# A change to a kernel

A Trainium2 kernel in raw Bass. Each change is traced through the code before it is run; then its result is given, and at the end why.

## The inputs

From the reference program:

~~~python
D_MODEL = 1024
BATCH = 1
SEQ = 256
DEPTH = 2
HEAD_DIM = 64
NSA_HEADS = 8
NSA_KV_HEADS = 2
NSA_GROUP = NSA_HEADS // NSA_KV_HEADS
MOBA_HEADS = 8
MIX_WIDTH = (NSA_HEADS + MOBA_HEADS) * HEAD_DIM
ROT_DIM = HEAD_DIM // 4
ROPE_THETA = 500000.0
CMP_LEN = 32
CMP_STRIDE = 16
CMP_HIDDEN = 256
SLC_BLOCK = 64
SLC_TOPN = 16
WINDOW = 512
MOBA_BLOCK = 256
MOBA_TOPK = 3
Q_BLOCK = 128
SLC_CHUNK = 128
MOBA_CHUNK = 32
D_FF = 2816
EPS = 1e-6
NEG = -1e30
FORCE_BONUS = 1e4
NSA_Q_COLS = NSA_HEADS * HEAD_DIM
NSA_KV_COLS = 3 * 2 * NSA_KV_HEADS * HEAD_DIM
NSA_GATE_COLS = NSA_HEADS * 3
MOBA_COLS = 3 * MOBA_HEADS * HEAD_DIM
IN_COLS = NSA_Q_COLS + NSA_KV_COLS + NSA_GATE_COLS + MOBA_COLS
RW_HEADS = 8
RW_HEAD_DIM = 64
RW_WIDTH = RW_HEADS * RW_HEAD_DIM
RW_DECAY_RANK = 64
RW_ICLR_RANK = 64
RW_GATE_RANK = 128
RW_COLS = 3 * RW_WIDTH + RW_DECAY_RANK + RW_ICLR_RANK + RW_GATE_RANK
RW_GN_EPS = 64e-5
RET_HEADS = 4
RET_QK_DIM = 64
RET_V_DIM = 128
RET_CHUNK = 128
def setup_inputs(seed=0):
    out = dict(first_inputs(seed))
    for name, value in second_inputs(seed + 1).items():
        if name != "x":
            out[name + "_2"] = value
    return out
def setup_inputs(seed=0):
    import zlib
    import numpy as np
    out = dict(_drawn_inputs(seed))
    spreads = {}
    factors = {'norm_ffn1': 3.579,
     'norm_mix': 4.318,
     'pos_ck': 8.0,
     'norm_ffn2': 4.128,
     'rw_w_up_2': 8.0,
     'rw_a0_2': 6.018,
     'rw_k_k_2': 4.867,
     'rw_k_a_2': 4.236,
     'rw_lnx_g_2': 5.402,
     'rw_lnx_b_2': 8.0,
     'sg_ln_g_2': 6.443,
     'sg_ln_b_2': 23.897,
     'ffn_conv_b_2': 4.942,
     'sg_b_2': 3.03}
    for name, (base, spread) in spreads.items():
        noise = np.random.default_rng([zlib.crc32(name.encode()), seed]).standard_normal(out[name].shape)
        drawn = base * np.exp(spread * noise) if base else spread * noise
        out[name] = __import__('jax').numpy.asarray(drawn.astype(out[name].dtype))
    for name, factor in factors.items():
        out[name] = (out[name] * factor).astype(out[name].dtype)
    return out
~~~

## The kernel

This version passes the check below. Parts that the changes do not touch are left out, as marked.

~~~python
from collections import Counter
from contextlib import ExitStack
import concourse.bass as bass
import numpy as np
from concourse import mybir
F32 = mybir.dt.float32
ALU = mybir.AluOpType
ACT = mybir.ActivationFunctionType
AX = mybir.AxisListType.X
P = 128
D = 1024
KT = D // P
S = 256
NT = S // P
DEPTH = 2
D_FF = 2816
# ... lines 17 to 19 left out
NH = 8
# ... lines 21 to 32 left out
FF_W = 2 * P
N_CHUNK = D_FF // FF_W
# ... lines 35 to 37 left out
    half = ROT // 2
# ... lines 39 to 65 left out
def plain(ap):
    return ap.bitcast(F32)
def matmul3(pe, out, lhs, rhs, start, stop):
    pe.matmul(out, lhs[0], rhs[0], start=start, stop=False)
    pe.matmul(out, lhs[0], rhs[1], start=False, stop=False)
    return pe.matmul(out, lhs[1], rhs[0], start=False, stop=stop)
def matmul_halves(pe, out, lhs, rhs, **kind):
    for rows in (slice(0, DH), slice(DH, P)):
        last = pe.matmul(out[rows], lhs[:, rows], rhs, **kind)
    return last
class Chip:
    pass
def load_gain(sp, c, gain, gain_loaded):
    sp.dma_start(c.gain, gain.unsqueeze(0).to_broadcast([P, D])).then_inc(gain_loaded, 16)
# ... lines 80 to 88 stand in the diff
        act.activation(c.h[:, t, cols], c.x[:, t, cols], ACT.Square, accum_out=c.stat[:, n:n + 1]).then_inc(s["sumsq_ready"], 1)
    act.wait_ge(s["sum_ready"], n0["sum_ready"] + t + 1)
    act.activation(c.stat[:, 6 + t:7 + t], c.stat[:, 4 + t:5 + t], ACT.Sqrt, bias=c.eps, scale=1.0 / D
                   ).then_inc(s["root_ready"], 1)
def inverse_root(dve, c, ph, t):
    s, n0 = ph.s, ph.n0
# ... lines 95 to 100 left out
def norm_vector(dve, c, ph, t):
# ... lines 102 to 104 left out
    for half in range(2):
        cols = slice(half * D // 2, (half + 1) * D // 2)
        dve.scalar_tensor_tensor(c.h[:, t, cols], c.x[:, t, cols], c.stat[:, 4 + t:5 + t], c.gain[:, cols],
                                 ALU.mult, ALU.mult).then_inc(ph.s["h_ready"], 1)
def keep_clock(pe, c, n):
# ... lines 110 to 124 stand in the diff
    return {n: stack.enter_context(nc.semaphore(f"{phase}_{n}")) for n in names.split()}
# ... lines 126 to 138 stand in the diff
NORM_COUNTS = dict(sumsq_ready=4, sum_ready=2, root_ready=2, rstd_ready=2, h_ready=4, turned=4, hT_high=4, hT_ready=4)
class Phase:
    prev = nxt = start = final = tables = None
    def __init__(self, nc, phase, names, same_as=None):
        if same_as:
            self.stack, self.s, self.n0 = None, same_as.s, same_as.n0 + same_as.counts
# ... lines 145 to 150 stand in the diff
    nums = [x.num for ph in phases for x in ph.s.values()]
    nc.all_engine_barrier(sems_to_clear=range(min(nums), max(nums) + 1))
    for ph in phases:
        if ph.stack:
            ph.stack.close()
class FfnMemory:
    def __init__(self, at, name, place):
        part = KT * FF_W
        def block(kind, col):
            return at(f"{name}_{kind}_{col}", col, [P, part], F32R if "split" in kind else F32)[:]
        self.hT = at(f"{name}_hT_split", place["hT"], [P, 2, KT, S], F32R)
        self.act = at(f"{name}_act_split", place["act"], [P, 2, 2, 2, S], F32R)
        self.arrived = [[block(f"arrived_gate_up{slot}", col) for col in cols] for slot, cols in enumerate(place["arrived"])]
# ... lines 164 to 168 left out
def blocks(first, *shape):
    width = KT * FF_W
    if not shape:
# ... lines 172 to 181 stand in the diff
    def split(tensor, part, slot):
        return tuple((tensor[slot][lo][part] if part < 2 else tensor[lo][slot]).rearrange(
            "p (k n) -> p k n", k=KT if part < 2 else 2) for lo in range(2))
    w = [[split(mem.parts if part < 2 else mem.down_parts, part, slot) for slot in range(2)] for part in range(3)]
    hT = (hT_parts[:, 0], hT_parts[:, 1])
    act_high, act_low = act_parts[:, 0], act_parts[:, 1]
    acts = c.work[:, 0:4 * S].rearrange("p (s f n) -> p s f n", s=2, f=2)
    if conv is not None:
# ... lines 190 to 200 left out
    def arrived(part, slot):
        return mem.arrived_down if part == 2 else mem.arrived[slot][part]
    def flat(a):
        return a.rearrange("p k n -> p (k n)")
    def sync(sp):
        def load_gu(i, slot, reuse):
            if reuse:
                sp.wait_ge(s["gu_split"], n0["gu_split"] + i * 2 - 2)
# ... lines 209 to 211 left out
        def load_down(i, slot, reuse):
            if reuse:
                sp.wait_ge(s["down_split"], n0["down_split"] + i)
            sp.dma_start(arrived(2, slot), weights[bass.ds(i * (3 * P) + 2 * P, P), :]).then_inc(s["down"], 16)
        def load_taps(i, slot, reuse):
            if conv is not None:
                if reuse:
                    sp.wait_ge(s["act_ready"], n0["act_ready"] + i * 2 - 2)
                sp.dma_start(taps[:, slot], conv[bass.ds(i * P, P), :]).then_inc(taps_loaded[slot], 16)
# ... lines 221 to 245 left out
    def scalar(act):
        def high_part(i, slot, n_loads, reuse, part):
            act.wait_ge(s[gu_loaded[part][slot]], n0[gu_loaded[part][slot]] + n_loads)
            if reuse:
                act.wait_ge(s["hidden_ready"], n0["hidden_ready"] + i * 2 - 2)
            act.activation(flat(w[part][slot][0]), arrived(part, slot), ACT.Copy).then_inc(s["gu_high"], 1)
        def high_gu(i, slot, n_loads, reuse):
            for part in range(2):
                high_part(i, slot, n_loads, reuse, part)
        def high_down(i, slot, reuse):
            act.wait_ge(s["down"], n0["down"] + i * 16 + 16)
# ... lines 257 to 262 stand in the diff
                act.activation(acts[:, slot, f], c.ps[2 * slot + f][:, 0:S], ACT.Silu).then_inc(s["silu_ready"], 1)
        def newest_tap(i, slot, n_loads):
            act.wait_ge(taps_loaded[slot], n_loads)
            for f in range(2):
                act.wait_ge(s["hidden_ready"], n0["hidden_ready"] + i * 2 + f + 1)
# ... lines 268 to 271 left out
        def silu_tapped(i, slot):
            for f in range(2):
                act.wait_ge(s["tapped"], n0["tapped"] + i * 2 + f + 1)
                act.activation(acts[:, slot, f], conv_buf[:, slot, f, 0], ACT.Silu).then_inc(s["silu_ready"], 1)
        def step(i, slot, n_loads, reuse_down):
# ... lines 277 to 280 left out
            else:
# ... lines 282 to 284 left out
                high_gu(i, slot, n_loads, True)
        if ph.prev:
            ph.prev.free_parts(act)
            high_part(0, 0, 16, False, 0)
# ... lines 289 to 302 stand in the diff
            step(i * 2 + LOOP0, 1, i * 16 + 32, True)
            step(i * 2 + LOOP0 + 1, 0, i * 16 + 48, True)
        last_load = 16 * (N_CHUNK // 2)
        if conv is None:
# ... lines 307 to 313 left out
            newest_tap(LAST, 0, last_load + 16)
            silu_tapped(LAST, 0)
    def low_part(dve, i, slot, part):
# ... lines 317 to 325 stand in the diff
            for part in range(2):
                low_part(dve, i, slot, part)
        def low_down(i, slot):
            dve.wait_ge(s["down_high"], n0["down_high"] + i + 1)
            high, low = w[2][slot]
            dve.tensor_tensor(flat(low), arrived(2, slot), plain(flat(high)), ALU.subtract).then_inc(s["down_split"], 1)
        def older_taps(i, slot):
            for f in range(2):
                dve.wait_ge(s["started"], n0["started"] + i * 2 + f + 1)
                for shift in (1, 2):
                    if shift == 2:
                        dve.wait_ge(s["tap_step"], n0["tap_step"] + i * 2 + f + 1)
# ... lines 338 to 341 left out
                    last.then_inc(s["tap_step"] if shift == 1 else s["tapped"], 1)
        def product(i, slot):
            for f in range(2):
                dve.wait_ge(s["silu_ready"], n0["silu_ready"] + i * 2 + f + 1)
                value, out = acts[:, slot, f], act_high[:, slot, f]
                up = c.ps[2 * slot + f][:, S:2 * S] if conv is None else conv_buf[:, slot, f, 1]
                dve.tensor_tensor(value, up, value, ALU.mult).then_inc(s["product_ready"], 1)
                dve.wait_ge(s["product_ready"], n0["product_ready"] + i * 2 + f + 1)
                dve.tensor_copy(out, value).then_inc(s["act_high"], 1)
                dve.wait_ge(s["act_high"], n0["act_high"] + i * 2 + f + 1)
                dve.tensor_tensor(act_low[:, slot, f], value, plain(out), ALU.subtract).then_inc(s["act_ready"], 1)
# ... lines 353 to 362 left out
        def first_gate(f, low_done):
            cols = slice(f * P, (f + 1) * P)
            value = arrived(0, 0).rearrange("p (k n) -> p k n", k=KT)[:, :, cols]
            high, low = (part[:, :, cols] for part in w[0][0])
            dve.tensor_copy(high, value).then_inc(s["first_high"], 1)
# ... lines 368 to 381 stand in the diff
        low_down(0, 0)
        step(2, 0)
        with dve.Fori(0, LOOPS) as i:
            step(i * 2 + LOOP0, 1)
            step(i * 2 + LOOP0 + 1, 0)
        if conv is None:
# ... lines 388 to 395 left out
        if ph.nxt:
            ph.nxt.vector_split(dve)
        for t in range(NT):
            for half in range(2):
                dve.wait_ge(s["bank_done"], n0["bank_done"] + 2 * t + half + 1)
# ... lines 401 to 419 stand in the diff
                    high, low = w[part][slot]
                    for k in range(KT):
                        if first and f == 0 and part == 0 and k in (0, KT // 2):
                            pe.wait_ge(s["hT_ready"], n0["hT_ready"] + (3 if k == 0 else 4))
                        last = matmul3(pe, bank[:, part * S:(part + 1) * S],
                                       (high[:, k, f * P:(f + 1) * P], low[:, k, f * P:(f + 1) * P]),
                                       (hT[0][:, k, :], hT[1][:, k, :]), k == 0, k == KT - 1)
                last.then_inc(s["hidden_ready"], 1)
        def down_bank(slot, f, t, half, start, stop):
            toks, cols = slice(t * P, (t + 1) * P), slice(half * 512, half * 512 + 512)
            return matmul3(pe, acc[t][half][:], (act_high[:, slot, f, toks], act_low[:, slot, f, toks]),
                           tuple(part[:, f, cols] for part in w[2][slot]), start, stop)
        def down(i, slot, first=False):
            pe.wait_ge(s["down_split"], n0["down_split"] + i + 1)
            for f in range(2):
                pe.wait_ge(s["act_ready"], n0["act_ready"] + i * 2 + f + 1)
                for t in range(NT):
# ... lines 437 to 444 stand in the diff
        with pe.Fori(0, LOOPS - 1) as i:
            hidden(i * 2 + LOOP0, 1)
            down(i * 2 + LOOP0 - 1, 0)
            hidden(i * 2 + LOOP0 + 1, 0)
            down(i * 2 + LOOP0, 1)
        hidden(LAST - 1, 1)
        down(LAST - 2, 0)
        hidden(LAST, 0)
        pe.wait_ge(s["down_split"], n0["down_split"] + LAST)
        pe.wait_ge(s["act_ready"], n0["act_ready"] + 2 * LAST)
        for t in range(NT if conv is not None else 1):
# ... lines 456 to 458 left out
        pe.wait_ge(s["down_split"], n0["down_split"] + N_CHUNK)
        pe.wait_ge(s["act_ready"], n0["act_ready"] + 2 * N_CHUNK)
        for half in range(2):
            down_bank(0, 0, 0, half, False, False)
            down_bank(0, 1, 0, half, False, True).then_inc(s["bank_done"], 1)
# ... lines 464 to 469 stand in the diff
        sp.wait_ge(s["h_ready"], n0["h_ready"] + 2 * NT)
    def free_first(sp):
        sp.wait_ge(s["gu_split"], n0["gu_split"] + 2 * N_CHUNK)
    def free_down(sp):
        sp.wait_ge(s["down_split"], n0["down_split"] + N_CHUNK)
    def free_parts(act):
        act.wait_ge(s["hidden_ready"], n0["hidden_ready"] + 2 * N_CHUNK)
    even, odd = 16 * (N_CHUNK - N_CHUNK // 2), 16 * (N_CHUNK // 2)
    ph.counts = Counter(gain_loaded=16, gate0=even, up0=even, gate1=odd, up1=odd, down=16 * N_CHUNK, gu_split=2 * N_CHUNK,
                        down_high=N_CHUNK, down_split=N_CHUNK, down_done=N_CHUNK - 2, bank_done=2 * NT, residual_done=2 * NT,
# ... lines 480 to 490 stand in the diff
class Ring:
    def __init__(self, ph, used, use_counts, arrived, parts):
        self.arrived, self.parts = arrived, parts
        self.s, self.n0, self.used, self.use_counts = ph.s, ph.n0, used, use_counts
    def load(self, sp, n, src):
# ... lines 496 to 498 left out
        sp.dma_start(self.arrived[n % RING][:, 0:width], src).then_inc(self.s[f"unit{n % RING}"], 16)
    def high(self, eng, n, width=UNIT, part=None):
# ... lines 501 to 503 left out
        cols = slice(0, width) if part is None else slice(part * width // 4, (part + 1) * width // 4)
        eng.activation(self.parts[n % RING][0][:, cols], self.arrived[n % RING][:, cols], ACT.Copy
                       ).then_inc(self.s["unit_high"], 4 if part is None else 1)
    def low(self, eng, n, width=UNIT, part=None):
        slot = n % RING
        cols = slice(0, width) if part is None else slice(part * width // 4, (part + 1) * width // 4)
        eng.wait_ge(self.s["unit_high"], self.n0["unit_high"] + 4 * n + (4 if part is None else part + 1))
        last = eng.tensor_tensor(self.parts[slot][1][:, cols], self.arrived[slot][:, cols],
                                 plain(self.parts[slot][0][:, cols]), ALU.subtract)
        if part in (None, 3):
            last.then_inc(self.s["unit_split"], 1)
    def operand(self, n, first, width):
        return tuple(self.parts[n % RING][lo][:, first:first + width] for lo in range(2))
RING_NAMES = " unit0 unit1 unit2 unit_high unit_split"
def both(parts, *index):
    return tuple(parts[(slice(None), lo, *index)] for lo in range(2))
# ... lines 520 to 527 left out
    c.ffn = FfnMemory(at, "ffn", dict(hT=32, act=4128, arrived_down=6176, arrived=(blocks(9200, 2), blocks(23152, 2)),
                                      parts=(blocks(13296, 2, 2), blocks(27248, 2, 2)), down_parts=blocks(35440, 2, 2)))
# ... lines 530 to 578 left out
NSA_COUNTS = dict(gain_loaded=16, unit0=96, unit1=80, unit2=80, pos_loaded=32, wc1_loaded=32, wc2_loaded=64,
# ... lines 580 to 583 left out
                  residual_done=4, projected=23, swapped=14, hid_ready=1, scored=48, kv_ready=1, p_turned=48,
                  cmp_scored=4, added=48, cmp_turned=1, cmp_summed=2, o_turned=4, nsa_out=2, out_ready=4, **NORM_COUNTS)
def nsa_phase(nc, c, gain, w_in, pos, w_c1, w_c2, w_out, same_as=None):
    ph = Phase(nc, "nsa",
                                "gain_loaded pos_loaded wc1_loaded wc2_loaded projected copied swapped sin_done rotated "
                                "kcols_ready pad_ready hid_ready gelu_ready repeated kv_ready kv_copied cmp_scored cmp_masked "
                                "cmp_max_ready cmp_shifted cmp_exp cmp_kept cmp_sum_ready cmp_turned cmp_pT_ready cmp_summed "
                                "scored masked exp_ready p_turned pT_ready added norm_step branch_read nsa_done moba_done o_turned "
                                "oT_high oT_ready nsa_out nsa_added out_ready residual_done" + NORM_NAMES + RING_NAMES, same_as)
    s, n0 = ph.s, ph.n0
# ... lines 594 to 602 left out
    ring = Ring(ph, "projected", [last + 1 for last in last_job] + [N_JOBS + 1], c.units_arrived, c.units_parts)
# ... lines 604 to 617 left out
    low = scratch(NT * 4 * NH)
# ... lines 619 to 632 left out
    def operands(t, b, h):
        if b == 3:
            rows = slice((h % 2) * DH, (h % 2 + 1) * DH)
# ... lines 636 to 670 left out
    def sync(sp):
        prev, before = ph.prev.s, ph.prev.n0
# ... lines 673 to 675 left out
        sp.wait_ge(prev["gu_split"], before["gu_split"] + 2 * N_CHUNK - 2)
        for n in range(N_IN):
            ring.load(sp, n, w_in[:, at:at + width(n)])
            at += width(n)
            if n == RING:
                sp.wait_ge(prev["bank_done"], before["bank_done"] + 2 * NT)
# ... lines 682 to 692 left out
    def gpsimd(pool):
        pool.wait_ge(ph.prev.s["act_ready"], ph.prev.n0["act_ready"] + 2 * N_CHUNK)
        pool.memset(c.hid, 0.0).then_inc(s["pad_ready"], 1)
    def scalar(act):
# ... lines 697 to 712 left out
        def exponent(u):
# ... lines 714 to 718 left out
            act.activation(probs[u % N_PLACES][:, 0:keys], scores[u % 3][:, 0:keys], ACT.Exp, scale=-1.0,
                           bias=low[:, col:col + 1], accum_out=total[:, col:col + 1]).then_inc(s["exp_ready"], 1)
        def copy_probs(u):
# ... lines 722 to 725 left out
            act.activation(probsT[u % N_PLACES][:, 0:keys], turned_place(u), ACT.Copy).then_inc(s["pT_ready"], 1)
        def o_high(n):
            t, ks = o_part(n)
            act.wait_ge(s["o_turned"], n0["o_turned"] + n + 1)
            act.wait_ge(s["projected"], n0["projected"] + N_JOBS)
            act.activation(c.hT_parts[:, 0, ks, t * P:(t + 1) * P], o_bank(n)[:].rearrange("p (k n) -> p k n", k=4),
                           ACT.Copy).then_inc(s["oT_high"], 1)
# ... lines 733 to 764 left out
    def vector(dve):
# ... lines 766 to 786 left out
        def key_columns():
            dve.wait_ge(s["copied"], n0["copied"] + 4)
            dve.wait_ge(s["pos_loaded"], n0["pos_loaded"] + 32)
            for v in range(2):
                for g in range(GROUPS):
                    raw = c.raw[:, CMP_T + 2 * v + g, :].rearrange("p (m j r) -> p r j m", r=2, j=8)
                    for half in range(2):
                        rows = slice(half * DH, (half + 1) * DH)
# ... lines 795 to 816 left out
        def compressed_shift():
# ... lines 818 to 825 left out
            dve.tensor_tensor(flat, flat, c_low.unsqueeze(2).to_broadcast([P, NT * NH, 16]),
                              ALU.subtract).then_inc(s["cmp_shifted"], 1)
# ... lines 828 to 840 left out
        def weights(t, b, n_b):
# ... lines 842 to 875 left out
        def mask(u):
# ... lines 877 to 882 left out
            dve.tensor_tensor_reduce(scores[u % 3][:, 0:keys], score_place(u), c.causal[:, S - keys:S],
                                     -SCALE, 3e38, ALU.add, ALU.min, low[:, col:col + 1]).then_inc(s["masked"], 1)
        def o_low(n):
            t, ks = o_part(n)
# ... lines 887 to 935 left out
        for t in range(NT):
            for half in range(2):
                b = 2 * t + half
                dve.wait_ge(s["out_ready"], n0["out_ready"] + b + 1)
                if b == 0:
# ... lines 941 to 946 stand in the diff
    def tensor(pe):
        if ph.start:
            ph.start.tables_ready(pe)
        turn_tensor(pe, c, FIRST_BANKS, ph)
        pe.wait_ge(s["hT_ready"], n0["hT_ready"] + 3)
# ... lines 952 to 961 left out
        def turned_job(i, ks):
            unit, col, _, _ = jobs[i]
            n_cols = WI_UNITS[unit][1]
            for k in ks:
                if i == 0 and k == KT // 2:
                    pe.wait_ge(s["hT_ready"], n0["hT_ready"] + 4)
# ... lines 968 to 1022 left out
        def compressed_scores(t, g):
# ... lines 1024 to 1026 left out
            rows = slice(g * DH, (g + 1) * DH)
# ... lines 1028 to 1042 left out
        def score_pair(u):
# ... lines 1044 to 1051 left out
            for v in (u, u + 1):
                rows, q, k, _ = operands(*units[v])
# ... lines 1054 to 1079 left out
        def turn_o(n):
            t, ks = o_part(n)
# ... lines 1082 to 1086 left out
        def out_rows(t, k, half):
            pe.wait_ge(s["unit_split"], n0["unit_split"] + N_IN + k // 2 + 1)
            pe.wait_ge(s["oT_ready"], n0["oT_ready"] + k // 4 * NT + t + 1)
            first, final = k == 0 or (t == 0 and k == 4), k == KT - 1 or (t == 0 and k == 3)
# ... lines 1091 to 1103 left out
            elif k == KT - 1:
                last.then_inc(s["out_ready"], 1)
# ... lines 1106 to 1134 left out
        turn_o(3)
        for k in (6, 7):
            for half in range(2):
# ... lines 1138 to 1143 stand in the diff
    def vector_norm(dve, t):
        norm_vector(dve, c, ph, t)
    def free_gain(sp):
        sp.wait_ge(s["h_ready"], n0["h_ready"] + 2 * NT)
# ... lines 1148 to 1156 left out
    ph.counts = Counter(NSA_COUNTS)
    ph.sync, ph.gpsimd, ph.scalar, ph.vector, ph.tensor = sync, gpsimd, scalar, vector, tensor
    ph.vector_split, ph.vector_norm = vector_split, vector_norm
    ph.free_gain, ph.free_first, ph.free_second = free_gain, free_first, free_second
    ph.free_down, ph.free_parts = free_down, free_parts
# ... lines 1162 to 1170 left out
        self.of = {key: self.sb[:, at:at + n] for key, (at, n) in place.items()}
# ... lines 1172 to 1175 left out
class Start:
# ... lines 1177 to 1180 left out
    def sync(self, sp):
        rows = self.x.rearrange("b (t p) d -> p (b t) d", p=P)
        sp.dma_start(self.c.x[:, 0, :], rows[:, 0, :]).then_inc(self.s["x0"], 16)
        self.shared.load(sp)
        sp.dma_start(self.c.x[:, 1, :], rows[:, 1, :]).then_inc(self.s["x1"], 16)
# ... lines 1186 to 1193 left out
def build(nc, a, out):
    with ExitStack() as ctx:
# ... lines 1196 to 1203 left out
        c.gain = c.work[:, D:2 * D]
        c.ps = [ctx.enter_context(nc.psum_tensor(f"bank{i}", [P, 512], F32)) for i in range(8)]
        first = constants()
        shared = Tables(nc, "shared", {k: first.pop(k) for k in SHARED}, a["constants_shared"], SHARED_BASE)
        c.ident, c.eps = shared.of["ident"], shared.of["eps"]
# ... lines 1209 to 1212 left out
        c2.half_sems, c2.x, c2.h, c2.stat, c2.work, c2.gain, c2.ps = c.half_sems, c.x, c.h, c.stat, c.work, c.gain, c.ps
        c2.ident, c2.eps = c.ident, c.eps
# ... lines 1215 to 1223 left out
def first_block(nc, c, c2, a, start, tables2, out):
    def ffn(l, name, same_as=None, **banks):
        return ffn_phase(nc, c, "ffn", c.ffn, a[f"norm_{name}"][l], a[name][l], same_as=same_as, **banks)
    def nsa(l, same_as=None):
        return nsa_phase(nc, c, a["norm_mix"][l], a["w_in"][l], (a["pos_ck"][l], a["pos_cv"][l]),
                         (a["w_ck1"][l], a["w_cv1"][l]), (a["w_ck2"][l], a["w_cv2"][l]), a["w_out"][l], same_as=same_as)
    def follow(before, ph):
        before.nxt, ph.prev = ph, before
    first_map(nc, c)
    ffn1 = ffn(0, "ffn1")
    ffn1.start = start
# ... lines 1235 to 1241 stand in the diff
    ffn3 = ffn(1, "ffn1", ffn2)
# ... lines 1243 to 1249 stand in the diff
    second_map(nc, c2)
    halves = [HalfUnits(c2, c2.half_sems, l) for l in range(DEPTH)]
    def rw_project(l):
# ... lines 1253 to 1303 left out
def final_norm_phase(nc, c, name, gain, out):
    ph = Phase(nc, name, "gain_loaded scaled stored" + NORM_NAMES)
    s = ph.s
    rows = c.work[:, 0:D]
    def sync(sp):
        sp.wait_ge(ph.prev.s["act_ready"], ph.prev.n0["act_ready"] + 2 * N_CHUNK)
        sp.dma_start(rows, gain.unsqueeze(0).to_broadcast([P, D])).then_inc(s["gain_loaded"], 16)
# ... lines 1311 to 1322 left out
        for half in range(2):
# ... lines 1324 to 1332 left out
    ph.sync, ph.scalar, ph.vector_split, ph.vector_norm = sync, scalar, vector_split, vector_norm
    return ph
def middle_norm(nc, c, gain):
    ph = Phase(nc, "norm_final", "gain_loaded residual_done" + NORM_NAMES)
    s = ph.s
    rows = c.work[:, 0:D]
    def load(sp):
        sp.dma_start(rows, gain.unsqueeze(0).to_broadcast([P, D])).then_inc(s["gain_loaded"], 16)
    def vector_norm(dve, t):
# ... lines 1342 to 1344 left out
        for half in range(2):
            cols = slice(half * D // 2, (half + 1) * D // 2)
            dve.scalar_tensor_tensor(c.x[:, t, cols], c.x[:, t, cols], c.stat[:, 4 + t:5 + t], rows[:, cols],
                                     ALU.mult, ALU.mult).then_inc(s["residual_done"], 1)
    ph.load, ph.vector_norm = load, vector_norm
# ... lines 1350 to 1353 left out
PAIRS = 4
# ... lines 1355 to 1367 left out
def second_constants():
    c = {}
    half = DH // 2
# ... lines 1371 to 1381 left out
    for h in range(RET_H):
        first = np.where(i >= j, gamma[h] ** np.maximum(i - j, 0), 0)
        c[f"ret_decay{h}"] = np.concatenate([first, first[:, :P]], 1).astype(np.float32)
    s, t = np.arange(P)[:, None], np.arange(P)[None, :]
    before, until = (s < t).astype(np.float32), (s <= t).astype(np.float32)
# ... lines 1387 to 1391 left out
    for level in range(1, LEVELS - 1):
        b = 2**level
        low = (s // (2 * b) == t // (2 * b)) & (s % (2 * b) >= b) & (t % (2 * b) < b)
# ... lines 1395 to 1436 left out
    c.low = at("level_rows", 39632, [P, 2, 512])
# ... lines 1438 to 1442 left out
    c.merged_parts = at("merged_parts", LOCAL, [P, 2, KT, S], F32R)
# ... lines 1444 to 1447 left out
class HalfUnits:
    NAMES = "half0 half1 half2 half_high half_split used"
    def __init__(self, c, s, layer):
        self.arrived, self.parts, self.s, self.layer = c.half_arrived, c.half_parts, s, layer
# ... lines 1452 to 1454 left out
    def split_of(self, n):
        return self.layer * N_HALF_UNITS + n + 1
    def used_of(self, n):
        return self.layer * (N_HALF_UNITS - RING) + n + 1
    def load(self, sp, n, src):
        if n >= RING:
            sp.wait_ge(self.s["half_split"], self.split_of(n - RING))
        sp.dma_start(self.arrived[n % RING], src).then_inc(self.s[f"half{n % RING}"], 16)
    def high(self, act, n):
# ... lines 1464 to 1466 left out
        act.activation(self.parts[n % RING][:, 0], self.arrived[n % RING], ACT.Copy).then_inc(self.s["half_high"], 1)
    def low(self, dve, n):
        dve.wait_ge(self.s["half_high"], self.split_of(n))
        high, low = both(self.parts[n % RING])
        dve.tensor_tensor(low, self.arrived[n % RING], plain(high), ALU.subtract).then_inc(self.s["half_split"], 1)
    def operand(self, n, first, width):
        return tuple(self.parts[n % RING][:, lo, first:first + width] for lo in range(2))
def rw_project_phase(nc, c, gain, w_in, vecs, w_up, a_up, g_up, halves, mix_w, arrived, parts, half_after):
    ph = Phase(nc, "rw_project", "gain_loaded vecs_loaded low_loaded "
                               "projected copied keep_ready mixed "
                               "thin_ready small_ready z_ready act_step kk_ready heads_summed norm_ready "
                               "swapped rotated v_turned v_copied rk_ready bonus_ready g_ready "
                               "dve_step centred exps_ready" + NORM_NAMES + RING_NAMES)
# ... lines 1480 to 1486 left out
    ring = Ring(ph, "projected", [last + 1 for last in last_job], arrived, parts)
# ... lines 1488 to 1501 left out
    def sync(sp):
        prev, before = ph.prev.s, ph.prev.n0
# ... lines 1504 to 1688 left out
    def tensor(pe):
        turn_tensor(pe, c, FIRST_BANKS, ph)
        pe.wait_ge(s["hT_ready"], 3)
        def project(lo, hi, after=None):
# ... lines 1693 to 1725 left out
        for j in range(PAIRS):
            for half, first_bank in ((0, 4), (1, 6)):
                rows = slice(half * DH, (half + 1) * DH)
# ... lines 1729 to 1770 left out
    ph.sync, ph.scalar, ph.vector, ph.tensor = sync, scalar, vector, tensor
    ph.vector_split, ph.vector_norm = vector_split, vector_norm
# ... lines 1773 to 1777 left out
FIRST_OUT = FIRST_BR0 + KT // 2
N_HALF_UNITS = FIRST_OUT + KT
# ... lines 1780 to 1791 left out
def scan_mix_phase(nc, c, lnx_g, lnx_b, sg_ln_g, sg_ln_b, sg_w, sg_b, ring, mix_w):
    ph = Phase(nc, "scan_mix", "lnx_loaded ln_loaded ws_loaded zeroed eye_ready sg_summed sg_mean "
                              "sg_squared sg_rooted sg_ready sg_done ret_scored decayed ret_used ret_squared "
                              "ret_summed ret_rooted ret_normed ret_done ws_turned ws_copied y_turned y_high y_copied "
                              "scored kept scored_t kept_t crossed cross_copied low_ready inner_ready inner_copied outer_ready updated x_turned x_copied "
                              "rhs_ready rhs_copied b_turned b_copied joined join_copied w_ready w_copied state_ready state_copied y_ready "
                              "factors_step gn_step centred squared summed rooted y_done rw_turned rw_high "
# ... lines 1799 to 1801 left out
    half_split, used = ring.s["half_split"], ring.s["used"]
# ... lines 1803 to 1811 left out
    low, inner = c.low[:], c.inner[:]
# ... lines 1813 to 1824 left out
    rows = a_rows.rearrange("p u n -> p (u n)")
# ... lines 1826 to 1828 left out
    factor = c.gt[:]
# ... lines 1830 to 1868 left out
    def scalar(act):
# ... lines 1870 to 1954 left out
        def turned_high(t):
            act.wait_ge(s["rw_turned"], t + 1)
            act.activation(c.y_rw_parts[:, 0, :, t * P:(t + 1) * P], bank4(2 + t), ACT.Copy).then_inc(s["rw_high"], 1)
# ... lines 1958 to 1993 left out
    def vector(dve):
# ... lines 1995 to 2033 left out
        def branch_low(i):
            t = i % NT
            dve.wait_ge(s["y_high"], i + 1)
            high, low_part = both(c.y_parts, i // NT, slice(None), slice(t * P, (t + 1) * P))
            dve.tensor_tensor(low_part, branch_bank(i), plain(high), ALU.subtract).then_inc(s["y_copied"], 1)
# ... lines 2039 to 2136 left out
        def centre(ch):
# ... lines 2138 to 2142 left out
            dve.tensor_tensor(heads(row), heads(row), wide(means), ALU.subtract).then_inc(s["centred"], 1)
# ... lines 2144 to 2154 left out
        def turned_low(t):
            dve.wait_ge(s["rw_high"], t + 1)
            high, low_part = both(c.y_rw_parts, slice(None), slice(t * P, (t + 1) * P))
            dve.tensor_tensor(low_part, bank4(2 + t), plain(high), ALU.subtract).then_inc(s["rw_copied"], 1)
# ... lines 2159 to 2183 left out
        for p in range(KT // 2):
# ... lines 2185 to 2194 left out
            dve.tensor_tensor(c.merged_parts[:, 1, two], merged[:, two], plain(c.merged_parts[:, 0, two]),
                              ALU.subtract).then_inc(s["merged_low"], 1)
        for m in range(FIRST_OUT, N_HALF_UNITS):
            after(m)
        for t in range(NT):
            for part in range(2):
                b = 2 * t + part
# ... lines 2202 to 2207 stand in the diff
    def tensor(pe):
        def gate(m):
            _, f, b = PIECES[m]
            pe.wait_ge(half_split, ring.split_of(m))
# ... lines 2212 to 2226 left out
        def branches(m):
            _, f, _ = PIECES[m]
            pe.wait_ge(half_split, ring.split_of(m))
# ... lines 2230 to 2237 left out
        def branch0(m):
            _, p, _ = PIECES[m]
            pe.wait_ge(half_split, ring.split_of(m))
# ... lines 2241 to 2244 left out
            for i in range(2):
                for k in range(4):
                    last = matmul3(pe, c.ps[p % 2][:, i * S:(i + 1) * S], ring.operand(m, (i * 4 + k) * P, P),
                                   both(c.y_rw_parts, k), k == 0, k == 3)
            last.then_inc(used, 1)
        def out_rows(m):
            _, k, _ = PIECES[m]
# ... lines 2252 to 2266 stand in the diff
            if kind == "gate":
                gate(m)
            elif kind == "branch" and b == 1:
                branches(m)
            elif kind == "branch":
# ... lines 2272 to 2306 left out
        def score(ch, j):
            n, toks = ch * PAIRS + j, slice(ch * P, (ch + 1) * P)
# ... lines 2309 to 2507 left out
        def turn_y(t):
            pe.wait_ge(s["y_done"], t + 1)
            for j in range(PAIRS):
                last = pe.transpose(c.ps[2 + t][:, j * P:(j + 1) * P], y[:, t, j * P:(j + 1) * P], c.ident)
# ... lines 2512 to 2515 left out
        turn_y(1)
        piece(TAIL + 9)
        for m in range(FIRST_BR0, N_HALF_UNITS - RING):
# ... lines 2519 to 2528 stand in the diff
        sp.wait_ge(s["merged_low"], KT // 2)
    def free_parts(act):
        act.wait_ge(s["merged_low"], KT // 2)
    ph.sync, ph.gpsimd, ph.scalar, ph.vector, ph.tensor = sync, gpsimd, scalar, vector, tensor
    ph.free_gain, ph.free_first, ph.free_second, ph.free_down, ph.free_parts = free_gain, free_first, free_first, free_first, free_parts
# ... lines 2534 to 2540 left out
        last = l + 1 == DEPTH
        project = final_norm_phase(nc, c, "final", a["final_g_2"], out) if last else rw_project(l + 1)
        scan_mix.nxt, conv_ffn.prev = conv_ffn, scan_mix
        conv_ffn.nxt, project.prev = project, conv_ffn
# ... lines 2545 to 2578 left out
def laid_out(a):
# ... lines 2580 to 2604 left out
    conv = np.concatenate([a.pop("ffn_conv_w_2"), a.pop("ffn_conv_b_2")[:, None]], 1)
# ... lines 2606 to 2616 left out
    for name, value in laid_out(inputs).items():
# ... lines 2618 to 2623 left out
~~~

## The check

Each version is built for the chip and then run in the instruction-level simulator with its race detector on. The run must end, and the outputs must be finite and agree with the reference within bounds. A version can fail by a data race, a semaphore race, a deadlock, NaN or inf, wrong values, a read of memory that it has not written, or a refusal by the build. The simulator fills memory that was never written with NaN and refuses most reads of bytes that still belong to an earlier tile.

## Change 1, to the kernel above

~~~diff
--- before.py
+++ after.py
@@ -80,9 +80,11 @@
 NORM_NAMES = " sumsq_ready sum_ready root_ready rstd_ready h_ready turned hT_high hT_ready"
 def root_table(act, c):
     act.activation(c.stat[:, 7:8], c.eps, ACT.Sqrt)
-def norm_scalar(act, c, ph, t, before=None):
+def norm_scalar(act, c, ph, t, before=None, between=None):
     s, n0 = ph.s, ph.n0
     for half in range(2):
+        if half and between:
+            between()
         n, cols = 2 * t + half, slice(half * D // 2, (half + 1) * D // 2)
         if before:
             before.x_ready(act, t, half)
@@ -110,15 +112,20 @@
     for _ in range(n):
         pe.matmul(c.ps[4][:, 0:P], c.ident, c.ident, start=True, stop=True)
 FIRST_BANKS = (0, 1, 2, 3)
+def turn_block(pe, c, banks, ph, b):
+    t, k0 = b // 2, (b % 2) * 4
+    pe.wait_ge(ph.s["h_ready"], ph.n0["h_ready"] + b + 1)
+    for k in range(k0, k0 + 4):
+        last = pe.transpose(c.ps[banks[b]][:, (k - k0) * P:(k - k0 + 1) * P], c.h[:, t, k * P:(k + 1) * P], c.ident)
+    last.then_inc(ph.s["turned"], 1)
+def turn_tile(pe, c, banks, ph, t):
+    for b in (2 * t, 2 * t + 1):
+        turn_block(pe, c, banks, ph, b)
 def turn_tensor(pe, c, banks, ph):
     for b in range(2 * NT):
-        t, k0 = b // 2, (b % 2) * 4
-        if ph.prev and t:
+        if ph.prev and b >= 2:
             keep_clock(pe, c, 2 if b % 2 else 9)
-        pe.wait_ge(ph.s["h_ready"], ph.n0["h_ready"] + b + 1)
-        for k in range(k0, k0 + 4):
-            last = pe.transpose(c.ps[banks[b]][:, (k - k0) * P:(k - k0 + 1) * P], c.h[:, t, k * P:(k + 1) * P], c.ident)
-        last.then_inc(ph.s["turned"], 1)
+        turn_block(pe, c, banks, ph, b)
     if ph.prev:
         keep_clock(pe, c, 4)
 def phase_semaphores(nc, stack, phase, names):
@@ -126,13 +133,14 @@
 def turned_block(c, banks, parts_of, b):
     t, k = b // 2, (b % 2) * 4
     return c.ps[banks[b]][:].rearrange("p (k n) -> p k n", k=4), parts_of[:, k:k + 4, t * P:(t + 1) * P]
-def turned_high_scalar(act, c, banks, ph, high):
-    for b in range(2 * NT):
+BLOCKS = range(2 * NT)
+def turned_high_scalar(act, c, banks, ph, high, of=BLOCKS):
+    for b in of:
         act.wait_ge(ph.s["turned"], ph.n0["turned"] + b + 1)
         bank, out = turned_block(c, banks, high, b)
         act.activation(out, bank, ACT.Copy).then_inc(ph.s["hT_high"], 1)
-def turned_low_vector(dve, c, banks, ph, high, low):
-    for b in range(2 * NT):
+def turned_low_vector(dve, c, banks, ph, high, low, of=BLOCKS):
+    for b in of:
         dve.wait_ge(ph.s["hT_high"], ph.n0["hT_high"] + b + 1)
         bank, out = turned_block(c, banks, low, b)
         dve.tensor_tensor(out, bank, plain(turned_block(c, banks, high, b)[1]), ALU.subtract).then_inc(ph.s["hT_ready"], 1)
@@ -145,6 +153,10 @@
         else:
             self.stack, self.n0 = ExitStack(), Counter()
             self.s = phase_semaphores(nc, self.stack, phase, names)
+    def turn_early(self, pe):
+        pass
+    def vector_between(self, dve):
+        pass
     def x_ready(self, eng, t, half):
         eng.wait_ge(self.s["residual_done"], self.n0["residual_done"] + 2 * t + half + 1)
 def end_phases(nc, *phases):
@@ -172,10 +184,10 @@
         return first
     step = width * int(np.prod(shape[1:]))
     return [blocks(first + n * step, *shape[1:]) for n in range(shape[0])]
-def ffn_phase(nc, c, phase, mem, gain, weights, factor=0.5, conv=None, turn_banks=FIRST_BANKS, same_as=None):
+def ffn_phase(nc, c, phase, mem, gain, weights, factor=0.5, conv=None, turn_banks=FIRST_BANKS, row_banks=(4, 5), same_as=None):
     ph = Phase(nc, phase, "gain_loaded gate0 gate1 up0 up1 down first_high first_low gu_high gu_split "
                           "down_high down_split hidden_ready silu_ready product_ready act_high act_ready down_done "
-                          "bank_done residual_done" + NORM_NAMES + (" taps0 taps1 started tap_step tapped" if conv is not None else ""), same_as)
+                          "bank_done residual_done up_split rows_ready rows_copied" + NORM_NAMES + (" taps0 taps1 started tap_step tapped" if conv is not None else ""), same_as)
     s, n0 = ph.s, ph.n0
     gu_loaded = (("gate0", "gate1"), ("up0", "up1"))
     hT_parts, act_parts = mem.hT, mem.act
@@ -257,6 +269,12 @@
             if reuse:
                 act.wait_ge(s["down_done"], n0["down_done"] + i - 1)
             act.activation(flat(w[2][slot][0]), arrived(2, slot), ACT.Copy).then_inc(s["down_high"], 1)
+        def copy_rows(t, part):
+            cols = slice(part * S, (part + 1) * S)
+            act.wait_ge(s["rows_ready"], n0["rows_ready"] + 2 * t + part + 1)
+            act.activation(c.h[:, t, cols], c.ps[row_banks[t]][:, cols], ACT.Copy).then_inc(s["rows_copied"], 1)
+        def turned_high(of=BLOCKS):
+            turned_high_scalar(act, c, turn_banks, ph, hT[0], of)
         def silu(i, slot):
             for f in range(2):
                 act.wait_ge(s["hidden_ready"], n0["hidden_ready"] + i * 2 + f + 1)
@@ -289,14 +307,23 @@
         if ph.start:
             ph.start.shared_ready(act)
         root_table(act, c)
-        for t in range(NT):
-            norm_scalar(act, c, ph, t, ph.prev or ph.start)
-            if ph.prev and t == 0:
-                high_part(0, 0, 16, False, 1)
-        turned_high_scalar(act, c, turn_banks, ph, hT[0])
-        if not ph.prev:
+        if ph.prev:
+            norm_scalar(act, c, ph, 0, ph.prev)
             high_part(0, 0, 16, False, 1)
-        high_gu(1, 1, 16, False)
+            norm_scalar(act, c, ph, 1, ph.prev, lambda: turned_high((0, 1)))
+            copy_rows(0, 0)
+            turned_high((2, 3))
+            high_part(1, 1, 16, False, 0)
+            copy_rows(0, 1)
+            high_part(1, 1, 16, False, 1)
+            copy_rows(1, 0)
+            copy_rows(1, 1)
+        else:
+            for t in range(NT):
+                norm_scalar(act, c, ph, t, ph.start)
+            turned_high()
+            high_part(0, 0, 16, False, 1)
+            high_gu(1, 1, 16, False)
         high_down(0, 0, False)
         step(2, 0, 32, False)
         with act.Fori(0, LOOPS) as i:
@@ -317,9 +344,23 @@
         dve.wait_ge(s["gu_high"], n0["gu_high"] + (i * 2 + part + (1 if ph.prev else 0)))
         high, low = w[part][slot]
         dve.tensor_tensor(flat(low), arrived(part, slot), plain(flat(high)), ALU.subtract).then_inc(s["gu_split"], 1)
+    def low_up(dve, q):
+        dve.wait_ge(s["gu_high"], n0["gu_high"] + 2)
+        ks = slice(2 * q, 2 * q + 2)
+        high, low = w[1][0]
+        value = arrived(1, 0).rearrange("p (k n) -> p k n", k=KT)[:, ks]
+        dve.tensor_tensor(low[:, ks], value, plain(high[:, ks]), ALU.subtract).then_inc(s["gu_split" if q == 3 else "up_split"], 1)
+    def turned_low(dve, of):
+        turned_low_vector(dve, c, turn_banks, ph, hT[0], hT[1], of)
     def vector_split(dve):
         low_part(dve, 0, 0, 0)
+    def vector_between(dve):
+        low_up(dve, 0)
+        turned_low(dve, (0, 1))
     def vector_norm(dve, t):
+        if t:
+            low_up(dve, 1)
+            low_up(dve, 2)
         norm_vector(dve, c, ph, t)
     def vector(dve):
         def low_gu(i, slot):
@@ -368,14 +409,14 @@
             dve.wait_ge(s["first_high"], n0["first_high"] + f + 1)
             dve.tensor_tensor(low, value, plain(high), ALU.subtract).then_inc(low_done, 1)
         if ph.prev:
-            turned_low_vector(dve, c, turn_banks, ph, hT[0], hT[1])
-            low_part(dve, 0, 0, 1)
+            low_up(dve, 3)
+            turned_low(dve, (2, 3))
         else:
             for t in range(NT):
                 norm_vector(dve, c, ph, t)
             dve.wait_ge(s["gate0"], n0["gate0"] + 16)
             first_gate(0, s["first_low"])
-            turned_low_vector(dve, c, turn_banks, ph, hT[0], hT[1])
+            turned_low(dve, BLOCKS)
             low_part(dve, 0, 0, 1)
             first_gate(1, s["gu_split"])
         low_gu(1, 1)
@@ -401,19 +442,56 @@
                 cols = slice(half * 512, half * 512 + 512)
                 dve.scalar_tensor_tensor(c.x[:, t, cols], acc[t][half][:], factor, c.x[:, t, cols],
                                          ALU.mult, ALU.add).then_inc(s["residual_done"], 1)
+                if ph.nxt and t and half == 0:
+                    ph.nxt.vector_between(dve)
             if ph.nxt:
                 ph.nxt.vector_norm(dve, t)
+    def turn_early(pe):
+        turn_tile(pe, c, turn_banks, ph, 0)
     def tensor(pe):
+        def rows(t, part, ks):
+            toks = slice(t * P, (t + 1) * P)
+            high, low = w[part][0]
+            for k in ks:
+                if part == 0 and k % 4 == 0:
+                    pe.wait_ge(s["hT_ready"], n0["hT_ready"] + 2 * t + k // 4 + 1)
+                last = matmul3(pe, c.ps[row_banks[t]][:, part * S:(part + 1) * S], (hT[0][:, k, toks], hT[1][:, k, toks]),
+                               (high[:, k, :], low[:, k, :]), k == 0, k == KT - 1)
+            if ks.stop == KT:
+                last.then_inc(s["rows_ready"], 1)
+        def turn_rows(t):
+            pe.wait_ge(s["rows_copied"], n0["rows_copied"] + 2 * t + 2)
+            for f in range(2):
+                for part in range(2):
+                    last = pe.transpose(c.ps[f][:, part * S + t * P:part * S + (t + 1) * P],
+                                        c.h[:, t, part * S + f * P:part * S + (f + 1) * P], c.ident)
+                if t:
+                    last.then_inc(s["hidden_ready"], 1)
+        def hidden_by_rows():
+            pe.wait_ge(s["gu_split"], n0["gu_split"] + 1)
+            rows(0, 0, range(KT))
+            for q in range(3):
+                pe.wait_ge(s["up_split"], n0["up_split"] + q + 1)
+                rows(0, 1, range(2 * q, 2 * q + 2))
+            turn_tile(pe, c, turn_banks, ph, 1)
+            pe.wait_ge(s["gu_split"], n0["gu_split"] + 2)
+            rows(0, 1, range(6, KT))
+            rows(1, 0, range(KT))
+            turn_rows(0)
+            rows(1, 1, range(KT))
         if ph.start:
             ph.start.shared_ready(pe)
-        turn_tensor(pe, c, turn_banks, ph)
-        def hidden(i, slot, first=False):
+        if not ph.prev:
+            turn_tensor(pe, c, turn_banks, ph)
+        def hidden(i, slot, first=False, after_first=None):
             for f in range(2):
                 bank = c.ps[2 * slot + f]
                 for part in range(2):
-                    if first and not ph.prev and f == 0:
+                    if after_first and f == 0 and part == 1:
+                        after_first()
+                    if first and f == 0:
                         pe.wait_ge(s["gu_split" if part else "first_low"], n0["gu_split" if part else "first_low"] + 1)
-                    elif first and not ph.prev:
+                    elif first:
                         pe.wait_ge(s["gu_split"], n0["gu_split"] + 2)
                     else:
                         pe.wait_ge(s["gu_split"], n0["gu_split"] + i * 2 + part + 1)
@@ -437,8 +515,12 @@
                     for half in range(2):
                         last = down_bank(slot, f, t, half, first and f == 0, False)
             last.then_inc(s["down_done"], 1)
-        hidden(0, 0, first=True)
-        hidden(1, 1)
+        if ph.prev:
+            hidden_by_rows()
+            hidden(1, 1, after_first=lambda: turn_rows(1))
+        else:
+            hidden(0, 0, first=True)
+            hidden(1, 1)
         down(0, 0, first=True)
         hidden(2, 0)
         down(1, 1)
@@ -464,6 +546,8 @@
         for half in range(2):
             for f in range(2 if conv is None else 0):
                 down_bank(1, f, 1, half, False, False)
+            if half and ph.nxt:
+                ph.nxt.turn_early(pe)
             down_bank(0, 0, 1, half, False, False)
             down_bank(0, 1, 1, half, False, True).then_inc(s["bank_done"], 1)
     def free_gain(sp):
@@ -480,11 +564,12 @@
                         **{name: 2 * N_CHUNK for name in "hidden_ready silu_ready product_ready act_high act_ready".split()},
                         **NORM_COUNTS)
     def count_first():
-        ph.counts.update(dict(gu_high=2 * N_CHUNK) if ph.prev else dict(gu_high=2 * N_CHUNK - 1, first_high=2, first_low=1))
+        ph.counts.update(dict(gu_high=2 * N_CHUNK, up_split=3, rows_ready=4, rows_copied=4) if ph.prev else dict(gu_high=2 * N_CHUNK - 1, first_high=2, first_low=1))
     ph.count_first = count_first
     ph.free_gain, ph.free_first, ph.free_second, ph.free_down, ph.free_parts = free_gain, free_first, free_first, free_down, free_parts
     ph.sync, ph.scalar, ph.vector, ph.tensor = sync, scalar, vector, tensor
     ph.vector_split, ph.vector_norm = vector_split, vector_norm
+    ph.turn_early, ph.vector_between = turn_early, vector_between
     return ph
 RING = 3
 UNIT = KT * 2 * P
@@ -941,6 +1026,8 @@
                     dve.wait_ge(s["nsa_added"], n0["nsa_added"] + 2)
                 cols = slice(half * 512, half * 512 + 512)
                 dve.tensor_tensor(c.x[:, t, cols], out_bank(t, 4, half)[:], c.x[:, t, cols], ALU.add).then_inc(s["residual_done"], 1)
+                if t and half == 0:
+                    ph.nxt.vector_between(dve)
             if t == 0:
                 ph.nxt.vector_split(dve)
             ph.nxt.vector_norm(dve, t)
@@ -1138,6 +1225,8 @@
                 out_rows(0, k, half)
         for half in range(2):
             for k in range(4, KT):
+                if half and k == 6:
+                    ph.nxt.turn_early(pe)
                 out_rows(1, k, half)
     def vector_split(dve):
         ring.low(dve, 0, width(0))
@@ -1235,7 +1324,7 @@
     ffn1.count_first()
     nsa1 = nsa(0)
     nsa1.start = start
-    ffn2 = ffn(0, "ffn2", ffn1, turn_banks=(3, 7, 5, 6))
+    ffn2 = ffn(0, "ffn2", ffn1, turn_banks=(3, 7, 5, 6), row_banks=(4, 7))
     follow(ffn1, nsa1)
     follow(nsa1, ffn2)
     ffn2.count_first()
@@ -1243,7 +1332,7 @@
     follow(ffn2, ffn3)
     ffn3.count_first()
     nsa2 = nsa(1, nsa1)
-    ffn4 = ffn(1, "ffn2", ffn3, turn_banks=(3, 7, 5, 6))
+    ffn4 = ffn(1, "ffn2", ffn3, turn_banks=(3, 7, 5, 6), row_banks=(4, 7))
     follow(ffn3, nsa2)
     follow(nsa2, ffn4)
     ffn4.count_first()
@@ -2202,6 +2291,8 @@
                 dve.wait_ge(s["out_ready"], b + 1)
                 cols = slice(part * 512, part * 512 + 512)
                 dve.tensor_tensor(c.x[:, t, cols], c.ps[4 + b][:], c.x[:, t, cols], ALU.add).then_inc(s["residual_done"], 1)
+                if t and part == 0:
+                    ph.nxt.vector_between(dve)
             if t == 0:
                 ph.nxt.vector_split(dve)
             ph.nxt.vector_norm(dve, t)
@@ -2252,15 +2343,15 @@
             pe.wait_ge(half_split, ring.split_of(m))
             pe.wait_ge(s["merged_low"], k // 2 + 1)
             for t in range(NT):
-                last = out_tile(m, t)
+                for part in range(2):
+                    last = out_tile(m, t, part)
             last.then_inc(used, 1)
-        def out_tile(m, t):
+        def out_tile(m, t, part):
             _, k, _ = PIECES[m]
-            for part in range(2):
-                last = matmul3(pe, c.ps[4 + 2 * t + part][:], both(c.merged_parts, k, slice(t * P, (t + 1) * P)),
-                               ring.operand(m, part * 512, 512), k == 0, k == KT - 1)
-                if k == KT - 1:
-                    last.then_inc(s["out_ready"], 1)
+            last = matmul3(pe, c.ps[4 + 2 * t + part][:], both(c.merged_parts, k, slice(t * P, (t + 1) * P)),
+                           ring.operand(m, part * 512, 512), k == 0, k == KT - 1)
+            if k == KT - 1:
+                last.then_inc(s["out_ready"], 1)
             return last
         def piece(m):
             kind, _, b = PIECES[m]
@@ -2519,10 +2610,13 @@
             piece(m)
         pe.wait_ge(s["merged_low"], KT // 2)
         for t in range(NT):
-            for m in range(N_HALF_UNITS - RING, N_HALF_UNITS):
-                if t == 0:
-                    pe.wait_ge(half_split, ring.split_of(m))
-                out_tile(m, t)
+            for part in range(2):
+                for m in range(N_HALF_UNITS - RING, N_HALF_UNITS):
+                    if t == 0 and part == 0:
+                        pe.wait_ge(half_split, ring.split_of(m))
+                    if t and part and m == N_HALF_UNITS - 1:
+                        ph.nxt.turn_early(pe)
+                    out_tile(m, t, part)
     def free_gain(sp):
         sp.wait_ge(s["merged_step"], KT)
     def free_first(sp):
~~~

### Trace

1. Hunks in order.
 - `norm_scalar` gains `between`, called before the second square.
 - `turn_block` and `turn_tile` are split from `turn_tensor` (banks `banks[b]`, reads `c.h`, `h_ready`, `turned`).
 - `turned_high_scalar` and `turned_low_vector` gain `of`.
 - `Phase` gets empty `turn_early` and `vector_between`.
 - `ffn_phase` gains `row_banks=(4, 5)` and the semaphores `up_split`, `rows_ready`, `rows_copied`.
 - ScalarE: `copy_rows` (reads `c.ps[row_banks[t]]`, writes `c.h`), and a reordered start when `ph.prev` is set.
 - VectorE: `low_up` in four k-pairs; `vector_between`; `vector_norm` with `low_up` 1 and 2; the `vector` start uses quarter 3.
 - VectorE in the ffn, nsa and scan_mix residual loops calls `vector_between` after `t=1, half=0`.
 - PE: `rows`, `turn_rows`, `hidden_by_rows`; `hidden(..., after_first)`; `turn_early` inside the final bank work of ffn, nsa and scan_mix; `out_tile` takes `part`.
 - `count_first` adds 3, 4, 4; ffn2 and ffn4 get `row_banks=(4, 7)`.

2. Default methods. `nsa_phase` and `final_norm_phase` build `Phase`, so `ph.nxt.turn_early(pe)` resolves to the empty method when the next phase is not an ffn. This closes.

3. Can the early turn deadlock? `turn_early` waits `h_ready` 2 of the next phase. VectorE gives these in `vector_norm(dve, 0)`, after the `t=0` residuals and before the `t=1` ones. PE has already issued all `t=0` output work: `out_rows(0, k, half)` precedes the loop over `out_rows(1, ...)`, and in scan_mix both `t=0` parts come first. ScalarE's first square waits `residual_done` 1 and 2, also met. No cycle here.

4. The between step. VectorE does residual `t=1, half=0` (`residual_done` 3), then `low_up(0)` waiting `gu_high` 2, then `turned_low((0, 1))` waiting `hT_high` 2. ScalarE issues `high_part(0, 0, 16, False, 1)` before `norm_scalar(1)`; its first square needs `residual_done` 3, and its `turned_high((0, 1))` needs `turned` 2 from `turn_early`. PE gave `out_ready` or `bank_done` for `half=0` before `turn_early`. Every wait has an earlier producer, so it closes.

5. Does writing `hT` early overwrite data the old phase still reads? In ffn to ffn, `hT` is read only by `hidden`; all of those matmuls precede `turn_early`, and the Trainium skill's tensor-engine page states that matmuls complete in program order, so `turned` covers them. In nsa the remaining `out_rows(1, ...)` use token columns 128 to 255 of the O operand, while blocks 0 and 1 write tokens 0 to 127. The exact maps at lines 530 to 578 and 1395 to 1447 are left out.

6. `low_up` against old weights. In ffn to ffn, `free_parts` waits `hidden_ready` `2 * N_CHUNK` before ScalarE's high part, and `gu_high` 2 carries this to VectorE. The nsa map is left out.

7. Early turn banks. For ffn2 to ffn3, blocks 0 and 1 go to banks 0 and 1; PE has waited `act_ready` `2 * N_CHUNK`, so both were consumed. For nsa to ffn2 the banks are 3 and 7, written only after `h_ready` 1 and 2. scan_mix outputs sit in `c.ps[4 + 2 * t + part]`, and banks 0 and 1 were consumed by the time `merged_low` reached 4.

8. Counts. `gu_split`: `low_part(0,0,0)` gives 1, `low_up(3)` gives 2, `low_gu(1, 1)` gives 4; `hidden(1, 1)` waits 3 and 4. `gu_high` is 4 after the two chunks. `up_split` reaches 3; `rows_ready` and `rows_copied` reach 4. `hidden_ready` rises twice in `turn_rows(1)`. All agree with `count_first` and `2 * N_CHUNK`.

9. Chunk-0 arithmetic. `rows` puts tokens on partitions: `hT[0][:, k, toks]` is [128,128] against `high[:, k, :]` [128,256]. The result for gate lands at columns 0:256 and for up at 256:512. `turn_rows` sends `part * S + f * P` of `c.h` to `c.ps[f]` at `part * S + t * P`, which is the layout `hidden` produced. The second `start` comes after the gate group has ended, so clearing the bank's bits loses no sum.

10. `c.h` reuse. `copy_rows(0, ...)` overwrites tile 0 after ScalarE waited `turned` 2; tile 1 is overwritten after `turned` 4. `turn_rows(t)` waits `rows_copied` `2t + 2`. Closed.

11. Is a row bank read while it is being written? PE finishes gate with
`last.then_inc(s["rows_ready"], 1)`, raising it to 1, and goes on to `rows(0, 1, range(2 * q, 2 * q + 2))`, writing columns 256:512 of the same `c.ps[row_banks[0]]`, bank 4. Its waits are `up_split` 1, 2, 3. ScalarE's `copy_rows(0, 0)` waits only `rows_ready` 1 and reads columns 0:256 of bank 4. PE never waits `rows_copied` before the up matmuls. The `up_split` producers do not follow the copy: ScalarE reaches the copy after its second root, which needs `sum_ready` 2 from `norm_vector(1)`, after `low_up(1)` and `low_up(2)`. So PE is free to run k 0..5 of up during the copy.

12. Tile 1 repeats it. `rows(1, 0)` raises `rows_ready` to 3; `turn_rows(0)` waits only `rows_copied` 2; `rows(1, 1, range(KT))` then writes columns 256:512 of bank 5 (or 7). `copy_rows(1, 0)` reads columns 0:256 of that bank after `rows_ready` 3. Eight k steps of three matmuls have no order with this copy. ScalarE issues it behind a 2048-column `high_part(1, 1, 16, False, 1)`, so overlap is likely.

13. Do disjoint columns excuse it? The PSUM page of the Trainium skill says that a TensorE write and a ScalarE read of one bank and quadrant at the same time collide even on disjoint columns, with no arbitration. All 128 partitions are used on both sides, so every quadrant is shared. The old `hidden` raised `hidden_ready` only after both parts of a bank were written, which kept the bank to one engine; the new split into two `rows_ready` steps loses that.

14. Weighing. Waits, counts and values close where lines are printed. The unordered pair in steps 11 and 12 occurs in each ffn with `ph.prev`, first at ffn2. The bytes are disjoint, so a detector that works on bytes alone would let it through, and the values would be right. By bank it is a conflict. The forecast is a PSUM bank conflict between `copy_rows(t, 0)` and `rows(t, 1, ...)`.

Verdict before the run: it fails with a data race (chance of passing: 36 in 100).

### Result

The version failed with a data race.

~~~text
PsumBankConflict: PSUM bank conflict (core 0): Activation READ(bank4) and the earlier PE WRITE(bank4) both use PSUM bank 4, partitions 0-31, and nothing orders them: the earlier instruction is PE instruction #2535 and engine Activation is only synchronized with PE instructions through #2517.
Prior Instruction I-6651 :  PE Matmult out=[dt.float32@bank4_set+256:[[512, 128], [1, 256]]] in=[dt.float32r@ffn_split_gate_up0_15344_60_set+1280:[[2048, 128], [1, 256]], dt.float32r@ffn_hT_split_52_set+3328:[[4096, 128], [1, 128]]] start_tensor_calc=False stop_tensor_calc=False tile_size=(128, 128) tile_position=(0, 0) 
Current Instruction I-1314 : ACT Activation wait:S[ffn_rows_ready]>=1 out=[dt.float32@normed_set:[[2048, 128], [1, 256]]] in=[dt.float32@bank4_set:[[512, 128], [1, 256]], 0, 1, 0] func=ActivationFunctionType.Copy  update:S[ffn_rows_copied]++1
~~~

## Trying a fix

Steps 11 to 13 found this fault. The message's Activation READ, `copy_rows(0, 0)` waiting `ffn_rows_ready` for 1, meets the PE WRITE at `bank4_set+256`, the up half; PE instruction #2535 lies beyond the #2517 that Activation has synchronized with. Tile 1 has the same slip.

~~~diff
--- before.py
+++ after.py
@@ -272,5 +272,5 @@
         def copy_rows(t, part):
             cols = slice(part * S, (part + 1) * S)
-            act.wait_ge(s["rows_ready"], n0["rows_ready"] + 2 * t + part + 1)
+            act.wait_ge(s["rows_ready"], n0["rows_ready"] + 2 * t + 2)
             act.activation(c.h[:, t, cols], c.ps[row_banks[t]][:, cols], ACT.Copy).then_inc(s["rows_copied"], 1)
         def turned_high(of=BLOCKS):
@@ -312,7 +312,7 @@
             high_part(0, 0, 16, False, 1)
             norm_scalar(act, c, ph, 1, ph.prev, lambda: turned_high((0, 1)))
-            copy_rows(0, 0)
             turned_high((2, 3))
             high_part(1, 1, 16, False, 0)
+            copy_rows(0, 0)
             copy_rows(0, 1)
             high_part(1, 1, 16, False, 1)
~~~

Both copies of a row bank now follow its last up matmul, and PE's next writes to that bank come after `turn_rows(1)` has waited `rows_copied` 4. `rows_ready` 2 needs only `h_ready` 4 and `gu_split` 2, and `rows_ready` 4 needs `rows_copied` 2, all produced earlier, so no cycle appears. Counts stay the same. The remaining risk is a fault that this one hid at the ffn2 to ffn3 handover, or at the scan_mix handover, where the memory map is left out. Chance of passing: 74 in 100.

The patched version passed the check.

The pass bears out the cause: with both copies of a tile waiting for `rows_ready` `2 * t + 2`, the conflict is gone, though nothing was run on a chip. It cures the fault and gives up the gate copy beside the up matmuls. Moving `copy_rows(0, 0)` was not tested alone. The forecast's "needs only `h_ready` 4 and `gu_split` 2" leaves out PE's waits for `gu_split` 1, `hT_ready` 2 and `up_split` 3; VectorE raises all three before `gu_split` 2, so the conclusion that no cycle appears stands.

## Why change 1 failed

The deciding rule is in the PSUM page of the Trainium skill: TensorE and ScalarE must not use one bank and quadrant at once, even at disjoint columns, and nothing arbitrates. Before the change, `hidden` raised `hidden_ready` for a bank only after both of its parts, and ScalarE's read waited for that. On a chip an overlap raises `PSUM_COLLISION` and the read may return wrong data (not run).

The trace in hindsight. Steps 11 and 13 decided it: the unordered pair on bank 4 and the bank rule.

Step 5 is false in one detail: `hT` is not read only by `hidden`, since in an ffn with `ph.prev` the matmuls of `rows` read it for chunk 0. Those matmuls also precede `turn_early`, so its conclusion stands. In step 3 the first square waits only for `residual_done` 1 and the second for 2, which changes nothing.

The result settles step 14's doubt: between two engines in PSUM the detector works by bank and quadrant, not by bytes alone. Step 12's second pair, `copy_rows(1, 0)` against `rows(1, 1, ...)`, is not named by the message; the patched version removes it too, since both copies of tile 1 wait for `rows_ready` 4.

Steps 5 and 6 rested on left-out memory maps. In step 7 the close for banks 3 and 7 after the nsa phase rested on left-out bank choices. In step 11 the producer of `sum_ready` is left out.

To carry over. When a completion signal for a PSUM bank is split so that a reader may start on one half, check whether TensorE still writes the other half of that bank without waiting for the reader; disjoint columns do not separate two engines in one bank and quadrant.
